# A change to a kernel

A Trainium2 kernel in raw Bass. Each change is traced through the code before it is run; then its result is given, and at the end why.

## The inputs

From the reference program:

~~~python
D_MODEL = 1024
BATCH = 1
SEQ = 256
DEPTH = 1
CHUNK = 64
PLE_DIM = 256
BRANCH_WIDTH = D_MODEL // 2
N_BRANCH = 4
SG_BLOCK = 128
SG_GROUPS = 4
SG_WIDTH = BRANCH_WIDTH
GLA_HEADS = 4
GLA_DK = 64
GLA_DV = BRANCH_WIDTH // GLA_HEADS
GLA_RANK = 16
GLA_TAU = 16.0
ATT_HEADS = 8
ATT_HD = BRANCH_WIDTH // ATT_HEADS
ATT_BAND = 9
MAX_REL = 256
REL_TABLE = CHUNK + MAX_REL
CONV_WIDTH = BRANCH_WIDTH
CONV_K = 31
D_FF = 4 * D_MODEL
EPS = 1e-6
NEG_INF = -1e30
IN_SPLITS = (SG_WIDTH, SG_WIDTH,
             GLA_HEADS * GLA_DK, GLA_HEADS * GLA_DK, GLA_HEADS * GLA_DV, GLA_HEADS * GLA_DV, GLA_RANK,
             ATT_HEADS * ATT_HD, ATT_HEADS * ATT_HD, ATT_HEADS * ATT_HD,
             CONV_WIDTH, CONV_WIDTH)
IN_COLS = 2 * SG_WIDTH + 2 * GLA_HEADS * GLA_DK + 2 * GLA_HEADS * GLA_DV + GLA_RANK + 3 * ATT_HEADS * ATT_HD + 2 * CONV_WIDTH
M_HEADS = 4
M_HEAD_DIM = 128
M_WIDTH = M_HEADS * M_HEAD_DIM
M_CONV = 4
M_CHUNK = 64
A_HEADS = 8
A_HEAD_DIM = 64
N_MOD = 6
def setup_inputs(seed=0):
    out = dict(first_inputs(seed))
    for name, value in second_inputs(seed + 1).items():
        if name != "x":
            out[name + "_2"] = value
    return out
def setup_inputs(seed=0):
    import zlib
    import numpy as np
    out = dict(_drawn_inputs(seed))
    spreads = {}
    factors = {'sg_ln_g': 4.262,
     'sg_ln_b': 8.0,
     'gla_b_a': 4.42,
     'gla_norm_g': 3.788,
     'conv_dw_b': 4.11,
     'conv_ln_g': 3.356,
     'conv_ln_b': 8.0,
     'b_gate': 8.0,
     'norm3_g': 8.0,
     'b_ple_gate': 8.0,
     'ada_b_2': 2.75,
     'norm1_g_2': 8.0,
     'norm2_g_2': 8.0,
     'normf_g_2': 26.611,
     'conv_b_2': 175.21,
     'm_norm_g_2': 31.552}
    for name, (base, spread) in spreads.items():
        noise = np.random.default_rng([zlib.crc32(name.encode()), seed]).standard_normal(out[name].shape)
        drawn = base * np.exp(spread * noise) if base else spread * noise
        out[name] = jnp.asarray(drawn.astype(out[name].dtype))
    for name, factor in factors.items():
        out[name] = (out[name] * factor).astype(out[name].dtype)
    return out
~~~

## The kernel

This version passes the check below. Parts that the changes do not touch are left out, as marked.

~~~python
from contextlib import ExitStack
import numpy as np
import concourse.bass as bass
from concourse import mybir
F32 = mybir.dt.float32
F32R = mybir.dt.float32r
I32 = mybir.dt.int32
ALU = mybir.AluOpType
ACT = mybir.ActivationFunctionType
AXX = mybir.AxisListType.X
D = 1024
T = 256
KD = 8
# ... lines 14 to 64 left out
NAMES = (["v", "gv", "ga", "gk", "cg", "ca", "u", "gq", "gr", "aq", "ak", "av",
          "gt0", "br0", "gt1", "br1", "gt2", "br2", "gt3", "br3", "wo", "ff1", "ff2", "ple", "pg",
          "mq0", "mq1", "mif", "mva", "mvb", "aqk", "av2", "mo", "gab", "pm", "pa", "wo2"]
         + [f"{a}{j}" for j in range(NF2 // 2) for a in ("zg", "zu")] + ["dn", "dy", "dz"])
# ... lines 69 to 71 left out
AFTER_VECTOR = ("br3", "wo", "ff2", "pa", "wo2", "dn", "dy", "dz") + tuple(f"zu{j}" for j in range(1, NF2 // 2))
ASIDE = {("gv", 1): 4, ("mva", 1): 4, ("zu1", 0): 6}
BESIDE = {"gk": (8, 16), "mva": (179, 8)}
def main_banks():
    out, n = {}, 0
    for name, (kind, w, lead, c0, m, K) in zip(NAMES, plan()):
        if name in ("ga", "mif"):
            continue
# ... lines 80 to 95 left out
    off, at = {}, 0
# ... lines 97 to 184 left out
TOK = (slice(0, 128), slice(128, 256))
XTILES = (slice(0, 1), slice(1, 4), slice(4, 8))
TAPS = [3] * 13 + [4] * 2 + [5] * 3 + [3, 2] + [1] * 10 + [2] * 7 + [3] * 11
class Signal:
    def __init__(self, h):
        self.h, self.n, self.value, self.fixed = h, 0, {}, False
    def up(self, *name, by=1):
        self.n += by
        for each in (name if isinstance(name[0], tuple) else (name,)):
            self.value[each] = self.n
        return self.h, by
    def at(self, *name):
        return self.h, self.value[name] if self.fixed else 0
# ... lines 198 to 201 left out
        self.engine, self.seen = engine, {}
    def wait_ge(self, h, value):
        if self.seen.get(h.name, 0) < value:
            self.seen[h.name] = value
            self.engine.wait_ge(h, value)
# ... lines 207 to 211 left out
def build(nc, A, out):
# ... lines 213 to 218 left out
    for name, after in STEPS.items():
# ... lines 220 to 228 left out
    with ctx:
# ... lines 230 to 232 left out
        def signals(names):
            of = [Signal(ctx.enter_context(nc.semaphore(name))) for name in names.split()]
            every.extend(of)
            return of
# ... lines 237 to 244 left out
        H = sb("H", [128, KD, T])
# ... lines 246 to 255 left out
        rbc, rbc2 = nrm[:, 3 * T:4 * T], nrm[:, 4 * T:5 * T]
        hv = [t512[i][:, j * T:(j + 1) * T] for i in range(2) for j in range(2)]
        banks = [ctx.enter_context(nc.psum_tensor(f"bank{i}", [128, 512], F32)) for i in range(8)]
# ... lines 259 to 351 left out
        a8r1 = sb("a8r1", [128, 2, T], F32, p3r)
        p3r.close()
        a8r = (a8r0, a8r1)
        p3g = ExitStack()
        gab = sb("gab", [128, 16, T], F32, p3g)
        p3g.close()
        p3.close()
        p4 = ExitStack()
        Uhi = sb("Uhi", [128, NF2, T], F32R, p4)
        Ulo = sb("Ulo", [128, NF2, T], F32R, p4)
        sg_ = sb("sg_", [128, 2, 512], F32, p4)
        p4.close()
        def col(name, i=0, p=slice(0, 128)):
            return cols[p, COFF[name] + i:COFF[name] + i + 1]
        def mat(name, n=128):
            return mats[:, MATS[name]:MATS[name] + n]
        ident = mat("I")
        pairv = lambda b: b[:, :].rearrange("p (j t) -> p j t", j=2)
        flat = lambda t, p: t[:, 2 * p:2 * p + 2, :].rearrange("p a t -> p (a t)")
        half = lambda j: slice(j * T, (j + 1) * T)
        TT = ((0, 0, 128), (1, 128, 384))
        pbuf = [(P1[:, 0, :], nrm[:, T:T + 384]), (P1[:, 1, :], nrm[:, T + 384:T + 768])]
        pbuf2 = [(P3[:, 0, 0, :], P3[:, 0, 1, :]), (P3[:, 1, 0, :], P3[:, 1, 1, :])]
        raw_in = signals(" ".join(f"raw{i}" for i in range(NRAW)))
        x_in = signals("x0 x1 x2")
        ar_in = signals("ar0 ar1 ar2 ar3")
        g1_in, cols_in, mats_in, bc1_in, sgw_in, wa2_in, tb_in, c_in, pos_in, pT_in, bc2_in, bg_in, stored = signals(
            "g1 cols_l mats_l bc1_l sgw_l wa2_l tb_l c_l pos_l pT_l bc2_l bg_l stored")
        hi, lo_v, mm, drained_s, drained_v = signals("hi lo_v mm drained_s drained_v")
        sq, added, summed, root, rstd = signals("sq added summed root rstd")
        ones_v, pad_g, sgm_g, tbm_g, mpad_g = signals("ones_v pad_g sgm_g tbm_g mpad_g")
        xh_s, xh_v = signals("xh_s xh_v")
        xa_m, xa_s, xa_v = signals("xa_m xa_s xa_v")
        xb_m, xb_s, xb_v = signals("xb_m xb_s xb_v")
        x4_m, x4_s, x4_v = signals("x4_m x4_s x4_v")
        ga_s, ga_v = signals("gain_s gain_v")
        ah_s, ah_v = signals("ahead_s ahead_v")
        xf_s, xf_v, xu_m, xu_s, xu_v = signals("xf_s xf_v xu_m xu_s xu_v")
        emb_s, emb_v, emb_m = signals("emb_s emb_v emb_m")
        conv_v, conv_s, conv_pe = signals("conv_v conv_s conv_pe")
        sg_v, sg_s, sg_pe = signals("sg_v sg_s sg_pe")
        gla_v, gla_s, gla_pe = signals("gla_v gla_s gla_pe")
        att_v, att_s, att_pe = signals("att_v att_s att_pe")
        att2_v, att2_s, att2_pe = signals("att2_v att2_s att2_pe")
        gate_s, merge_v, merge_s = signals("gate_s merge_v merge_s")
        res_v, trig_v, trig_s = signals("res_v trig_v trig_s")
        ada_v, ada_s, ada_pe, red_v, mod_v, mod_s = signals("ada_v ada_s ada_pe red_v mod_v mod_s")
        r2_v, aw_v, aw_pe, aw_s, rb_v = signals("r2_v aw_v aw_pe aw_s rb_v")
        shift_s, shift_v, mqk_v, mqk_s = signals("shift_s shift_v mqk_v mqk_s")
        fin_v, fin_s, ifg_v, ifg_s, ifg_pe = signals("fin_v fin_s ifg_v ifg_s ifg_pe")
# ... lines 402 to 408 stand in the diff
                return raw_s.rearrange("p (k c) -> p k c", k=8)[:, :, 0:n], to[:, :, T:T + n]
            k = 4 * (s - first - 1)
            return raw_s.rearrange("p (k c) -> p k c", k=4), to[:, k:k + 4, 0:T]
        def beside(s):
            for name, (first, n) in BESIDE.items():
                if first <= s < first + 3:
                    return name
        joined = {"gk": (Ghi, Glo), "mva": (shifted[:, 0, :, :], shifted[:, 1, :, :])}
        def landed(s):
            return raw_in[s % NRAW].at(s)
        def low(s):
            return lo_v.at(s)
        main = {of: banks[n] for of, n in main_banks().items()}
        def drained(name, p):
            return (drained_s if drained_s.has(name, p) else drained_v).at(name, p)
        def sync_program(sp):
            w = Waiting(sp)
            def load_slab(s):
                if s >= NRAW:
                    w.wait_ge(*hi.at(s - NRAW))
                    w.wait_ge(*low(s - NRAW))
                sp.dma_start(raw[:, s % NRAW, :], A["stream"][s]).then_inc(*raw_in[s % NRAW].up(s, by=16))
            def fetch(n):
                if n < NADA:
                    if n >= 4:
                        w.wait_ge(*ada_v.at(n - 4))
                    else:
                        w.wait_ge(*gla_s.at("hi", 3))
                        w.wait_ge(*gla_v.at("lo", 3))
                        w.wait_ge(*gla_pe.at("o", 1))
                    sp.dma_start(arows[:, n % 4, :],
                                 A["ada"][n // 8, 16 * (n % 8):16 * (n % 8) + 16, :].rearrange("i (g c) -> (i g) c", g=8)
                                 ).then_inc(*ar_in[n % 4].up(n, by=16))
            def ada():
                fetch(0)
                fetch(1)
                fetch(2)
                for n in range(NADA):
                    fetch(n + 3)
                    yield
            def rope():
                for n, p in enumerate(ROPE):
                    w.wait_ge(*drained("aqk", p))
                    if n >= 2:
                        w.wait_ge(*rope_v.at("done", ROPE[n - 2]))
                    for q in range(4):
                        to, of = slice(32 * q, 32 * q + 32), slice(32 * (q ^ 1), 32 * (q ^ 1) + 32)
                        sp.dma_start(a8r[n % 2][to, :, :], a8[of, 2 * p:2 * p + 2, :]
                                     ).then_inc(*turn_in[n % 2].up(p, by=16))
                    yield
            tasks = {"ada": ada(), "rope": rope()}
            for q, c in enumerate(XTILES):
                sp.dma_start(H[:, c, :], A["xT"][:, c, :]).then_inc(*x_in[q].up("in", by=16))
                load_slab(q)
            load_slab(3)
            sp.dma_start(cols[:, 8:NCOL], A["cols"][:, 8:NCOL]).then_inc(*cols_in.up("in", by=16))
            load_slab(4)
            load_slab(5)
            sp.dma_start(mats[:, :], A["mats"]).then_inc(*mats_in.up("in", by=16))
            load_slab(6)
            for name in NAMES:
                if name == "gt1":
                    w.wait_ge(*gla_pe.at("o", 1))
                    w.wait_ge(*gla_v.at("lo", 3))
                    at = COFF["c"]
                    for g in range(8):
                        sp.dma_start(csil[g::8, :].rearrange("i (q k) -> i q k", k=8),
                                     A["cols"][:, at:at + 8].rearrange("(q i) k -> i q k", i=16)
                                     ).then_inc(*c_in.up("in", by=16))
                if name == "gq":
                    sp.dma_start(TB[:, :, :], A["TB"]).then_inc(*tb_in.up("in", by=16))
                if name == "ff1":
                    w.wait_ge(*mm.at("wo", 3))
                    sp.dma_start(posi, A["pos"]).then_inc(*pos_in.up("in", by=16))
                    sp.dma_start(pT, A["pT"]).then_inc(*pT_in.up("in", by=16))
                if name == "mq0":
                    w.wait_ge(*mm.at("pg", 3))
                    w.wait_ge(*aw_v.at(3))
                    at = COFF["bmi"]
                    sp.dma_start(bgates[:, :], A["cols"][0:8, at:at + 1].rearrange("c o -> o c").broadcast_to([128, 8]),
                                 allow_slow_non_contiguous=True
                                 ).then_inc(*bg_in.up("in", by=16))
                    sp.dma_start(bc2[:, :], A["bc2"]).then_inc(*bc2_in.up("in", by=16))
                for what, n in EVENTS[name]:
                    if what == "pair":
                        continue
                    for s in ((7, 8) if n == 1 else (n + 7,)):
                        if n >= 1 and n == int(n) and s < NS:
                            load_slab(int(s))
                    for task in sp_steps.get(n, ()):
                        if task in tasks:
                            next(tasks[task], None)
                    if n == 7:
# ... lines 502 to 513 stand in the diff
                pe.matmul(banks[b][:, 0:128], ones[:, :], mats[:, 0:128], start=True, stop=True)
            def between():
                for b in BETWEEN.values():
                    plain(b)
                    yield
            def total(tag, b):
                w.wait_ge(*ones_v.at("set"))
                w.wait_ge(*added.at(tag, 3))
                pe.matmul(banks[b][:, 0:T], ones[:, :], acc, start=True, stop=True).then_inc(*summed.up(tag))
            def r1():
                w.wait_ge(*ones_v.at("set"))
                w.wait_ge(*added.at("r1", 4))
                for tt in range(2):
                    i = pe.matmul(banks[5][:, tt:tt + 1], t512[0][:, tt * 128:tt * 128 + 128], ones[:, 0:1],
                                  start=True, stop=True)
                i.then_inc(*summed.up("r1c"))
                pe.matmul(banks[3][:, 0:T], ones[:, :], t512[0][:, 0:T], start=True, stop=True
                          ).then_inc(*summed.up("r1"))
                yield
            def conv():
                w.wait_ge(*att_v.at("lo", 3))
                for n, tag in enumerate(("mean", "var")):
                    w.wait_ge(*conv_v.at("sum", tag))
                    pe.matmul(banks[3][:, 0:T], ones[:, :], scr[:, n * 512:n * 512 + T], start=True, stop=True
                              ).then_inc(*conv_pe.up(tag))
                    yield
            def ga():
                w.wait_ge(*mats_in.at("in"))
                for tt in range(2):
                    w.wait_ge(*ga_s.at("rows", tt))
                    i = pe.transpose(banks[6][0:16, tt * 128:tt * 128 + 128], gat[:, tt, :], ident)
                i.then_inc(*gla_pe.up("ga"))
                yield
            def sg():
                for gp in range(2):
                    b = banks[(4, 7)[gp]]
                    w.wait_ge(*sgm_g.at("set"))
                    w.wait_ge(*sg_v.at("done", 1))
                    w.wait_ge(*drained("gv", 1))
                    for j in range(2):
                        g = 2 * gp + j
                        for n in range(2):
                            i = pe.matmul(b[:, j * 256 + n * 128:j * 256 + n * 128 + 128],
                                          vt[:, n, g * 128:(g + 1) * 128], sgw[:, g, :], start=True, stop=True)
                    i.then_inc(*sg_pe.up(gp))
                    yield
            def gla():
                w.wait_ge(*drained_v.at("ga", 0))
                w.wait_ge(*wa2_in.at("in"))
                for tt in range(2):
                    i = pe.matmul(banks[5][:, tt * 256:(tt + 1) * 256], aT[0:16, tt * 128:(tt + 1) * 128], wa2[:, :],
# ... lines 565 to 581 left out
                for c in range(4):
                    tt, ps = c // 2, slice(64 * (c % 2), 64 * (c % 2) + 64)
# ... lines 584 to 593 left out
                for pr in range(2):
                    for c in range(4):
                        at = slice(pr * 256 + c * 64, pr * 256 + c * 64 + 64)
                        for hf in range(2):
                            hs = slice(64 * hf, 64 * hf + 64)
# ... lines 599 to 610 left out
            def att():
                for hp in range(4):
                    for hf in range(2):
                        hs = slice(64 * hf, 64 * hf + 64)
# ... lines 615 to 626 left out
                    for hf in range(2):
                        b, sp = banks[6 + hf], pbuf[hf][0]
# ... lines 629 to 631 left out
                        for j in range(3):
                            i = pe.transpose(b[:, j * 128:(j + 1) * 128], sp[:, j * 128:(j + 1) * 128], ident)
# ... lines 634 to 678 left out
            def mlstm():
                for hp in range(2):
# ... lines 681 to 706 left out
                    for i in range(2):
                        h, b = 2 * hp + i, banks[3 + i]
                        vs = slice(h * 128, (h + 1) * 128)
# ... lines 710 to 721 left out
            def att2():
                for hp in range(4):
                    w.wait_ge(*rope_v.at("done", hp // 2))
                    w.wait_ge(*rope_v.at("done", 2 + hp // 2))
                    for hf in range(2):
                        hs = slice(64 * hf, 64 * hf + 64)
# ... lines 728 to 734 left out
                    for hf in range(2):
                        b, sp = banks[5 + hf], pbuf2[hf][0]
                        w.wait_ge(*att2_v.at("w", hp, hf))
                        for j in range(3):
                            i = pe.transpose(b[:, j * 128:(j + 1) * 128], sp[:, j * 128:(j + 1) * 128], ident)
# ... lines 740 to 762 left out
            def ready(name, k):
# ... lines 764 to 825 left out
                if name in ("dn", "dy", "dz"):
# ... lines 827 to 847 left out
            def weights(n=1):
# ... lines 849 to 854 left out
                at = slice(o * 128, (o + n) * 128)
# ... lines 856 to 860 left out
            def first_product(name):
# ... lines 862 to 864 left out
                ts = [slice(tt * 128, (tt + 1) * 128) for tt in range(2)]
                for k in range(K):
                    s, o = u // SLAB, u % SLAB
                    at = slice(o * 128, o * 128 + m)
# ... lines 869 to 890 left out
            for name in NAMES[1:]:
                kind, _, _, _, m, K = PLAN[name]
                if name in ("ga", "mif"):
                    u += SLAB
                    tick()
                    continue
                if kind == "T":
                    bs = [bank(name, tt) for tt in range(2)]
                    for k in range(K):
# ... lines 900 to 906 left out
                        for tt in range(2):
                            o, ts, last = bs[tt][:, 0:m], slice(tt * 128, (tt + 1) * 128), k == K - 1
# ... lines 909 to 918 left out
                    continue
# ... lines 920 to 952 left out
                if name == "dz":
                    w.wait_ge(*added.at("r5", 6))
                    for h in range(2):
                        pe.matmul(banks[3 + h][:, 0:1], acc[:, TOK[h]], ones[:, 0:1], start=True, stop=False)
# ... lines 957 to 960 left out
                    for h in range(2):
                        w.wait_ge(*rstd.at("r5", h))
                        pe.matmul(banks[5 + h][:, 0:128], ones[:, :], t512[0][:, TOK[h]], start=True, stop=True
                                  ).then_inc(*spread_pe.up(h))
        def vector_program(v):
# ... lines 966 to 993 left out
            def split_x(gain, rb, m_, s_, v_, hi_, lo_):
                for k in range(10):
                    if k < 8:
                        if k >= 4:
                            w.wait_ge(*v_.at(k - 4))
                        v.scalar_tensor_tensor(out=hv[k % 4], in0=H[:, k, :], scalar=gain(k), in1=rb,
# ... lines 1000 to 1006 left out
            def split_shifted(gain, shift, rb, m_, s_, v_):
                def rest(k):
# ... lines 1009 to 1012 left out
                def scaled(k):
                    if k >= 4:
                        w.wait_ge(*v_.at(k - 4))
                    v.scalar_tensor_tensor(out=hv[k % 4], in0=H[:, k, :], scalar=gain(k), in1=rb,
# ... lines 1017 to 1023 left out
                rest(0)
                rest(1)
                scaled(4)
                rest(2)
                yield
                scaled(5)
                rest(3)
                scaled(6)
                rest(4)
                yield
                scaled(7)
                rest(5)
                yield
                rest(6)
                rest(7)
# ... lines 1039 to 1136 left out
            def gla():
# ... lines 1138 to 1155 left out
                for c in range(4):
# ... lines 1157 to 1161 left out
                    for pr in range(2):
                        for hf in range(2):
                            hs = slice(64 * hf, 64 * hf + 64)
# ... lines 1165 to 1287 left out
            def sums():
                w.wait_ge(*ada_pe.at("turned"))
                by = mod[:, :].rearrange("p (g j) -> p j g", g=8)
                for b, j, n in ((6, 0, 4), (7, 4, 2)):
                    i = v.tensor_reduce(by[:, j:j + n, :], banks[b][:, 0:128 * n].rearrange(
# ... lines 1293 to 1308 left out
            def r2():
# ... lines 1310 to 1317 left out
                v.tensor_tensor(rbc2, rbc, rbc, ALU.mult).then_inc(*r2_v.up("sq"))
                yield
            def xb():
                w.wait_ge(*rb_v.at("rb"))
                yield from split_shifted(lambda k: modg[:, k:k + 1], lambda k: mod[:, k:k + 1], rbc2, xb_m, xb_s, xb_v)
# ... lines 1323 to 1341 left out
            def final():
                w.wait_ge(*rstd.at("A"))
                for k in range(8):
                    v.scalar_tensor_tensor(out=H[:, k, :], in0=H[:, k, :], scalar=col("fg", k), in1=rbc,
# ... lines 1346 to 1507 left out
            def scaled_low(k, g, hi_, lo_, tile=None):
                return v.scalar_tensor_tensor(out=lo_[:, k, 0:T], in0=H[:, k if tile is None else tile, :], scalar=g,
# ... lines 1510 to 1558 left out
            def low_z(q):
                at = slice(2 * (q % 2), 2 * (q % 2) + 2)
# ... lines 1561 to 1567 left out
            def fin_b(p):
# ... lines 1569 to 1572 left out
                for j in range(2):
                    v.tensor_tensor(mpad[:, 2 * p + j, 3:3 + T], bs[j][:, 0:T], rbc2, ALU.mult
# ... lines 1575 to 1587 left out
            def fin_zu():
# ... lines 1589 to 1600 left out
                w.wait_ge(*zg_s.at("g0"))
# ... lines 1602 to 1604 left out
                i.then_inc(*zg_v.up(0))
# ... lines 1606 to 1612 left out
            def after_pair(name, p, b):
                pair = slice(2 * p, 2 * p + 2)
# ... lines 1615 to 1622 left out
                elif name == "wo":
                    w.wait_ge(*mm.at(name, p))
                    v.tensor_tensor(H[:, pair, :], pairv(b), H[:, pair, :], ALU.add).then_inc(*drained_v.up((name, p)))
# ... lines 1626 to 1633 left out
                elif name == "ff2":
                    w.wait_ge(*mm.at(name, p))
                    w.wait_ge(*r2_v.at("sq"))
                    for j in range(2):
                        i = v.tensor_tensor(ftmp[:, half(j)], b[:, half(j)], rbc2, ALU.mult)
                    i.then_inc(*drained_v.up((name, p)))
                    w.wait_ge(*drained_v.at(name, p))
                    v.tensor_tensor(H[:, pair, :], H[:, pair, :], ftmp[:, :].rearrange("p (j t) -> p j t", j=2), ALU.add
# ... lines 1642 to 1644 left out
                elif name == "pg":
# ... lines 1646 to 1651 left out
                    if p == 3:
# ... lines 1653 to 1656 left out
                        for j in range(2):
                            w.wait_ge(*emb_m.at(p, j))
                            v.tensor_tensor(H[:, 6 + j, :], H[:, 6 + j, :], ple[:, 6 + j, :], ALU.add
# ... lines 1660 to 1668 left out
                    v.tensor_tensor(H[:, pair, :], H[:, pair, :], ple[:, pair, :], ALU.add).then_inc(*res_v.up(name, p))
                elif (name, p) == ("mq0", 0):
                    w.wait_ge(*aw_s.at("root"))
                    v.reciprocal(rbc2, std).then_inc(*rb_v.up("rb"))
                elif name in ("mva", "mvb"):
                    w.wait_ge(*mm.at(name, p))
                    w.wait_ge(*bc2_in.at("in"))
                    at = slice(0, T) if name == "mva" else slice(T, 2 * T)
# ... lines 1677 to 1697 left out
                elif name in ("wo2", "dn"):
                    w.wait_ge(*mm.at(name, p))
                    at = 16 if name == "wo2" else 40
                    for j in range(2):
                        k = 2 * p + j
                        i = v.scalar_tensor_tensor(out=H[:, k, :], in0=b[:, half(j)], scalar=mod[:, at + k:at + k + 1],
                                                   in1=H[:, k, :], op0=ALU.mult, op1=ALU.add)
                    i.then_inc(*drained_v.up((name, p)))
                    if name == "wo2":
                        ahead("wo2", p, lambda k: modg[:, 8 + k:9 + k], hi0, lo0)
                        add_squares("r4", p, t512[0])
                    else:
                        add_squares("r5", p, t512[p % 2])
                elif name == "dy":
                    w.wait_ge(*mm.at(name, p))
                    v.scalar_tensor_tensor(out=H[:, 6, :], in0=b[:, 0:T], scalar=mod[:, 46:47], in1=H[:, 6, :],
                                           op0=ALU.mult, op1=ALU.add).then_inc(*drained_v.up((name, p)))
                    w.wait_ge(*sq.at("r5", 6))
                    w.wait_ge(*added.at("r5", 2))
                    v.tensor_tensor(acc, acc, t512[1][:, 0:T], ALU.add).then_inc(*added.up("r5", 6))
                elif name == "dz":
                    w.wait_ge(*mm.at(name, p))
                    for h in range(2):
                        v.scalar_tensor_tensor(out=H[:, 7, TOK[h]], in0=b[:, TOK[h]], scalar=mod[:, 47:48],
                                               in1=H[:, 7, TOK[h]], op0=ALU.mult, op1=ALU.add
                                               ).then_inc(*drained_v.up(name, p, h))
                elif (name, p) == ("zg0", 0):
                    reciprocal("r4", rbc)
                elif name[:2] == "zu" and name != "zu0":
                    j = int(name[2:])
                    w.wait_ge(*mm.at(name, p))
                    w.wait_ge(*drained("zg%d" % j, 0))
                    v.tensor_tensor(sg_[:, j % 2, :], b[:, :], sg_[:, j % 2, :], ALU.mult
                                    ).then_inc(*drained_v.up((name, p)))
                    low_u(j)
            def after(name):
                if name == "ff1":
                    w.wait_ge(*emb_s.at("hi"))
                    v.tensor_tensor(Blo[:, :, :], pT, Bhi[:, :, :].bitcast(F32), ALU.subtract).then_inc(*emb_v.up("lo"))
                if name == "ple":
                    reciprocal("r3", rbc)
                    shift("pg", mod[:, 0:8], hib, lob)
                if name == "pa":
                    shift("wo2", mod[:, 24:32], hi0, lo0)
                if name == "dz":
                    for h in range(2):
                        w.wait_ge(*root.at("r5", h))
                        v.reciprocal(rbc[:, h:h + 1], std[:, h:h + 1]).then_inc(*rstd.up("r5r", h))
                        w.wait_ge(*rstd.at("r5r", h))
                        v.tensor_scalar(t512[0][:, TOK[h]], ident, rbc[:, h:h + 1], None, ALU.mult
                                        ).then_inc(*rstd.up("r5", h))
                    for h in range(2):
                        w.wait_ge(*fg_s.at("dy"))
                        w.wait_ge(*spread_pe.at(h))
# ... lines 1752 to 1757 stand in the diff
                                            ).then_inc(*out_v.up(h, q))
            v.memset(ones[:, :], 1.0).then_inc(*ones_v.up("set"))
            w.wait_ge(*g1_in.at("in"))
            def first_low(k):
                w.wait_ge(*x_in[(k > 0) + (k > 3)].at("in"))
                w.wait_ge(*xh_s.at(k))
                scaled_low(k % 4, col("n1g", k), Yhi[1 + k // 4], Ylo[1 + k // 4], k).then_inc(*xh_v.up(k))
            for q in range(2):
                first_low(q)
                c = slice(q * 512, q * 512 + 512)
                w.wait_ge(*hi.at("half", q))
                v.tensor_tensor(wlo[:, 0, c], raw[:, 0, c], whi[:, 0, c].bitcast(F32), ALU.subtract
                                ).then_inc(*lo_v.up(("half", q), (q - 1,)))
            for s in range(1, 4):
                first_low(2 * s)
                first_low(2 * s + 1)
                low_part(s)
            w.wait_ge(*sq.at("r1", 1))
            v.tensor_tensor(t512[0][:, :], t512[0][:, :], t512[1][:, :], ALU.add).then_inc(*added.up("r1", 1))
            w.wait_ge(*sq.at("r1", 3))
            v.tensor_tensor(scr[:, 0:512], scr[:, 0:512], scr[:, 512:1024], ALU.add).then_inc(*added.up("r1", 2))
            w.wait_ge(*added.at("r1", 2))
            v.tensor_tensor(t512[0][:, :], t512[0][:, :], scr[:, 0:512], ALU.add).then_inc(*added.up("r1", 3))
            w.wait_ge(*added.at("r1", 3))
            v.tensor_tensor(t512[0][:, 0:T], t512[0][:, 0:T], t512[0][:, T:2 * T], ALU.add).then_inc(*added.up("r1", 4))
            for name in NAMES:
                for what, n in EVENTS[name]:
                    if what == "pair":
                        if (name, n) in ENDS and ENDS[name, n] >= 1 and name != "pg" and (name, n) not in (("br3", 3), ("pa", 3)):
                            low_part(ENDS[name, n] + 3)
                        after_pair(name, n, main[name, n])
                        continue
                    if n == int(n) and n >= 1 and n != LATE:
                        low_part(int(n) + 3)
                    for task in v_steps.get(n, ()):
                        if task in tasks:
                            next(tasks[task], None)
                    if n == LATE:
                        low_part(int(n) + 3)
                after(name)
        def scalar_program(a):
            w = Waiting(a)
            highs = set()
            def high_part(s):
                if s >= NS or s in highs:
                    return
                highs.add(s)
                w.wait_ge(*landed(s))
                if s >= NHL:
                    w.wait_ge(*mm.at("slab", s - NHL))
                if name := beside(s):
                    x, y = narrow(name, s, raw[:, s % NRAW, :], joined[name][0])
                    a.activation(y, x, ACT.Copy).then_inc(*hi.up(s))
                    return
                a.activation(whi[:, s % NHL, :], raw[:, s % NRAW, :], ACT.Copy).then_inc(*hi.up(s))
            def square(tag, p, t):
                a.activation(t, H[:, 2 * p:2 * p + 2, :], ACT.Square).then_inc(*sq.up((tag, p)))
# ... lines 1815 to 1818 left out
            def split_x(m_, s_, hi_):
                for k in range(8):
                    w.wait_ge(*m_.at(k))
                    a.activation(hi_(k), hv[k % 4], ACT.Copy).then_inc(*s_.up(k))
# ... lines 1823 to 1845 left out
            def conv():
                w.wait_ge(*conv_pe.at("mean"))
                a.activation(cg[:, 0, :], banks[3][:, 0:T], ACT.Copy, scale=1.0 / 512).then_inc(*conv_s.up("mu"))
# ... lines 1849 to 1856 left out
                for ct in range(4):
# ... lines 1858 to 1861 left out
                    a.activation(Yhi[0][:, ct, :], ypad[:, ct, 0:T], ACT.Copy).then_inc(*conv_s.up("hi", ct))
                    yield
            def sg():
# ... lines 1865 to 1872 left out
                for gp in range(2):
                    w.wait_ge(*sg_v.at("mul", gp))
                    a.activation(flat(Yhi[0], gp), scr[:, gp * 512:(gp + 1) * 512], ACT.Copy
                                 ).then_inc(*sg_s.up("hi", gp))
                    yield
            def gla():
# ... lines 1879 to 1892 left out
                for hf in range(2):
# ... lines 1894 to 1901 left out
                    for pr in range(2):
                        h = 2 * pr + hf
                        w.wait_ge(*gla_v.at("w", h))
                        a.activation(Yhi[2][:, h, :], gr[:, h, :], ACT.Copy).then_inc(*gla_s.up("hi", h))
# ... lines 1906 to 1915 left out
            def turned(hp, bank0, buf, s_, pe_):
                for hf in range(2):
# ... lines 1918 to 1920 left out
                    a.activation(buf[hf][1], banks[bank0 + hf][:, 0:384], ACT.Copy).then_inc(*s_.up("p", hp, hf))
            def att():
                for hp in range(4):
# ... lines 1924 to 1928 left out
                    a.activation(Yhi[1][:, hp, :], banks[3][:, 0:T], ACT.Copy).then_inc(*att_s.up("hi", hp))
                    yield
            def att2():
                for hp in range(4):
# ... lines 1933 to 1942 left out
                    a.activation(Yahi[:, hp, :], t, ACT.Copy).then_inc(*att2_s.up("hi", hp))
                    yield
            def trig():
                for dst, shift, name in ((sinT, 0.0, "sin"), (cosT, float(np.float32(np.pi / 2)), "cos")):
                    w.wait_ge(*trig_v.at("angle", shift))
                    for q in range(4):
                        r = slice(32 * q, 32 * q + 32)
# ... lines 1950 to 1965 left out
            def emb():
                for p in range(4):
# ... lines 1968 to 1971 left out
                    for j in range(2):
                        i = a.activation(araw[:, p % 2, 512 + j * T:512 + (j + 1) * T], H[:, 2 * p + j, :], ACT.Square,
# ... lines 1974 to 2003 left out
            def mlstm():
                for hp in range(2):
# ... lines 2006 to 2014 left out
                    for i in range(2):
                        w.wait_ge(*ml_pe.at("t", hp, i))
                        a.activation(Wt[:, i, :], banks[3 + i][:, 0:384], ACT.Copy).then_inc(*ml_s.up("p", hp, i))
# ... lines 2018 to 2027 left out
                    for i in range(2):
                        h = 2 * hp + i
                        w.wait_ge(*ml_v.at("y", h))
                        a.activation(Ymhi[:, h, :], hsc[:, i, 1, :], ACT.Copy).then_inc(*ml_s.up("hi", h))
# ... lines 2032 to 2053 left out
            def zfin():
# ... lines 2055 to 2058 left out
                i.then_inc(*zg_s.up("g0"))
                yield
                w.wait_ge(*zg_v.at(0))
                a.activation(flat(Uhi, 0), sg_[:, 0, :], ACT.Copy).then_inc(*xu_s.up(0))
# ... lines 2063 to 2066 left out
            def gain(tag, p, of):
                w.wait_ge(*(drained_v if tag == "wo" else res_v).at(tag, p))
                for k in (2 * p, 2 * p + 1):
                    a.activation(Ahi[:, k, :], H[:, k, :], ACT.Copy, scale=col(of, k)).then_inc(*ga_s.up((tag, k)))
            def ahead(tag, p, g, hi_):
# ... lines 2072 to 2074 left out
                for k in (2 * p, 2 * p + 1):
                    if (tag, p) == ("pg", 3):
                        w.wait_ge(*res_v.at(tag, p, k - 6))
                    a.activation(hi_[:, k, 0:T], H[:, k, :], ACT.Copy, scale=g(k)).then_inc(*ah_s.up((tag, k)))
            def shift(tag, src, hi_):
                for c in (T, T + 1):
                    a.activation(hi_[:, :, c], src, ACT.Copy).then_inc(*shift_s.up(tag, c))
# ... lines 2082 to 2097 left out
            def after_pair(name, p, b):
                pair = slice(2 * p, 2 * p + 2)
# ... lines 2100 to 2103 left out
                elif name == "gk":
                    rows(name, p, gk[:, p, :], ACT.Copy)
                elif name == "gv":
                    rows(name, p, gv[:, p, :], ACT.Copy)
                elif name == "gq":
                    copied(name, p, b[:, :], gq[:, :, :], ACT.Copy, scale=0.125)
                elif name == "gr":
                    copied(name, p, b[:, :], gr[:, pair, :], ACT.Silu)
                elif name == "aq":
                    copied(name, p, b[:, :], aq[:, pair, :], ACT.Copy, scale=0.125)
                elif name == "ak":
                    copied(name, p, b[:, :], ak[:, pair, :], ACT.Copy)
                elif name == "av":
                    copied(name, p, b[:, :], av[:, p, :], ACT.Copy)
# ... lines 2118 to 2124 left out
                elif name == "br3":
                    q = slice(2 * (p % 2), 2 * (p % 2) + 2)
                    if p == 3:
                        for j in range(2):
                            w.wait_ge(*merge_v.at(name, p, j))
                            a.activation(Zhi[1][:, 2 + j, :], merged[:, 6 + j, :], ACT.Copy).then_inc(*merge_s.up(p, j))
                        return
                    w.wait_ge(*merge_v.at(name, p))
                    a.activation(Zhi[p // 2][:, q, :], merged[:, pair, :], ACT.Copy).then_inc(*merge_s.up(p))
# ... lines 2134 to 2138 left out
                elif name == "ff1":
# ... lines 2140 to 2148 left out
                    a.activation(flat(Fhi, p), t[:, :], ACT.Copy).then_inc(*xf_s.up(p))
# ... lines 2150 to 2154 left out
                elif name == "ple":
                    w.wait_ge(*emb_v.at("lo"))
                    copied(name, p, b[:, :], ple[:, pair, :], ACT.Copy)
# ... lines 2158 to 2174 left out
                elif name == "av2":
                    copied(name, p, b[:, :], av2[:, p, :], ACT.Copy)
# ... lines 2177 to 2180 left out
                elif name == "pa":
                    w.wait_ge(*merge2_v.at(p))
                    a.activation(Mhi[:, pair, :], mg2[:, pair, :], ACT.Copy).then_inc(*merge2_s.up(p))
# ... lines 2184 to 2198 left out
                elif name[:2] == "zu" and name != "zu0":
                    j = int(name[2:])
                    w.wait_ge(*drained_v.at(name, p))
                    a.activation(flat(Uhi, j), sg_[:, j % 2, :], ACT.Copy).then_inc(*xu_s.up(j))
                elif name == "dn":
                    if p == 0:
                        a.activation(spare, ones[:, 0:1], ACT.Sqrt)
                    if p >= 2:
                        w.wait_ge(*added.at("r5", p - 2))
                    w.wait_ge(*drained_v.at(name, p))
                    square("r5", p, t512[p % 2][:, :])
                    w.wait_ge(*sq.at("r5", p))
                    for k in (2 * p, 2 * p + 1):
                        i = a.activation(H[:, k, :], H[:, k, :], ACT.Copy, scale=col("mfg", k))
                    i.then_inc(*fg_s.up(p))
                elif name == "dy":
                    w.wait_ge(*added.at("r5", 1))
                    w.wait_ge(*drained_v.at(name, p))
                    a.activation(t512[1][:, half(0)], H[:, 6, :], ACT.Square).then_inc(*sq.up("r5", 6))
                    w.wait_ge(*sq.at("r5", 6))
                    a.activation(H[:, 6, :], H[:, 6, :], ACT.Copy, scale=col("mfg", 6)).then_inc(*fg_s.up("dy"))
                elif name == "dz":
                    for h in range(2):
                        w.wait_ge(*drained_v.at(name, p, h))
                        a.activation(t512[1][:, T + 128 * h:T + 128 * h + 128], H[:, 7, TOK[h]], ACT.Square
                                     ).then_inc(*sq.up("r5", 7, h))
            def after(name):
                if name[:2] == "gt":
                    w.wait_ge(*drained_s.at(name, 3))
                    for p in range(2):
                        g = gates[:, 4 * p:4 * p + 4, :]
                        a.activation(g, g, ACT.Sigmoid).then_inc(*gate_s.up(name[2], p))
                if name == "ff1":
                    w.wait_ge(*pT_in.at("in"))
                    a.activation(Bhi[:, :, :], pT, ACT.Copy).then_inc(*emb_s.up("hi"))
                if name == "ple":
                    w.wait_ge(*rstd.at("r2"))
                    square_root("r3", 3)
                    w.wait_ge(*mod_v.at("mod"))
                    shift("pg", mod[:, 0:8], hib)
                if name == "mo":
                    w.wait_ge(*drained_s.at(name, 1))
                    a.activation(mo[:, :, :], mo[:, :, :], ACT.Sigmoid).then_inc(*mo_s.up("mo"))
                if name == "pa":
                    w.wait_ge(*merge2_v.at("lo", 3))
                    shift("wo2", mod[:, 24:32], hi0)
                if name == "dz":
                    for h in range(2):
                        w.wait_ge(*summed.at("r5", h))
                        a.activation(std[:, h:h + 1], banks[3 + h][:, 0:1], ACT.Sqrt, scale=1.0 / D, bias=col("eps")
# ... lines 2249 to 2254 stand in the diff
                             ).then_inc(*xh_s.up(k))
            a.dma_start(cols[:, 0:8], A["cols"][:, 0:8]).then_inc(*g1_in.up("in", by=16))
            w.wait_ge(*ones_v.at("set"))
            a.activation(spare, ones[:, 0:1], ACT.Copy)
            w.wait_ge(*g1_in.at("in"))
            for q in range(2):
                first_high(q)
                c = slice(q * 512, q * 512 + 512)
                w.wait_ge(*landed(0))
                a.activation(whi[:, 0, c], raw[:, 0, c], ACT.Copy).then_inc(*hi.up(("half", q), (q - 1,)))
            for s in range(1, 4):
                first_high(2 * s)
                first_high(2 * s + 1)
                high_part(s)
            for p, t in enumerate((t512[0][:, :], t512[1][:, :], scr[:, 0:512], scr[:, 512:1024])):
                square("r1", p, t)
            for name in NAMES:
                for what, n in EVENTS[name]:
                    if what == "pair":
                        if name in AFTER_VECTOR and (name, n) in ENDS:
                            high_part(ENDS[name, n] + 4)
                        after_pair(name, n, main[name, n])
                        continue
                    if n == int(n):
                        high_part(int(n) + 4)
                    for task in s_steps.get(n, ()):
                        if task in tasks:
                            next(tasks[task], None)
                after(name)
        def gpsimd_program(g):
            w = Waiting(g)
            g.memset(ypad[:, :, 0:30], 0.0).then_inc(*pad_g.up("set"))
            w.wait_ge(*pad_g.at("set"))
            w.wait_ge(*sgw_in.at("in"))
            g.memset(sgw[64:128, :, 0:64], 0.0).then_inc(*sgm_g.up("set"))
            w.wait_ge(*sgm_g.at("set"))
            w.wait_ge(*tb_in.at("in"))
            g.memset(TB[0:64, :, 64:128], NEG).then_inc(*tbm_g.up("first"))
            w.wait_ge(*tbm_g.at("first"))
            g.memset(TB[0:64, :, 320:384], NEG).then_inc(*tbm_g.up("set"))
            w.wait_ge(*tbm_g.at("set"))
# ... lines 2296 to 2301 stand in the diff
            program(Silent())
        for signal in every:
            signal.n, signal.fixed = 0, True
        for program, engine in programs:
            program(engine)
def _cols_of(v):
    v = np.asarray(v).reshape(-1)
    return v.reshape(-1, 128).T
def _arrays(x):
    f = np.float32
    out = {}
    parts = []
    for kind, w, lead, c0, m, k in plan():
        a = np.asarray(x[w])[lead]
        n = m * 128 if kind == "F" else m
        end = LIMIT.get((w, c0), c0 + n)
        a = a[:, c0:end]
        if a.shape[1] < n:
            a = np.concatenate([a, np.zeros((a.shape[0], n - a.shape[1]), f)], axis=1)
        assert a.shape == (128 * k, n), (w, c0, a.shape, k, n)
        if kind == "F":
            j = min(m, 2)
            parts.append(a.reshape(k, 128, m // j, j, 128).transpose(1, 2, 0, 3, 4).reshape(128, -1))
        else:
            parts.append(a.reshape(k, 128, n).transpose(1, 0, 2).reshape(128, -1))
    ns = n_slabs()
    pad = ns * SLAB * 128 - sum(p.shape[1] for p in parts)
    parts.append(np.zeros((128, pad), f))
    s = np.concatenate(parts, axis=1)
    out["stream"] = np.ascontiguousarray(s.reshape(128, ns, SLAB * 128).transpose(1, 0, 2))
    off, n = columns()
    c = np.zeros((128, n), f)
    def put(name, v):
        c[:, off[name]:off[name] + v.shape[1]] = v
    put("n1g", _cols_of(x["norm1_g"]))
    put("n2g", _cols_of(x["norm2_g"]))
    put("n3g", _cols_of(x["norm3_g"]))
    put("fg", _cols_of(x["final_g"]))
    put("m1g", _cols_of(x["norm1_g_2"]))
    put("m2g", _cols_of(x["norm2_g_2"]))
    put("mfg", _cols_of(x["normf_g_2"]))
    put("bgate", _cols_of(x["b_gate"]))
    put("bple", _cols_of(x["b_ple_gate"]))
    put("clg", _cols_of(x["conv_ln_g"]))
    put("clb", _cols_of(x["conv_ln_b"]))
    put("cb", _cols_of(x["conv_dw_b"]))
    put("cw", np.asarray(x["conv_dw_w"])[0].reshape(31, 4, 128).transpose(2, 1, 0).reshape(128, 124))
    put("glag", _cols_of(x["gla_norm_g"]))
    b = np.asarray(x["b_in_2"])[0]
    c[0:8, off["bmi"]] = b[2048:2056]
# ... lines 2352 to 2388 left out
    out["bc1"] = np.ascontiguousarray(np.broadcast_to(bc[None, :], (128, 1792)))
    out["bc2"] = np.ascontiguousarray(np.broadcast_to(b[None, 1024:1536], (128, 512)))
    out["pos"] = np.ascontiguousarray(np.broadcast_to(np.asarray(x["positions_2"]).astype(np.int32), (128, T)))
# ... lines 2392 to 2416 left out
~~~

## The check

Each version is built for the chip and then run in the instruction-level simulator with its race detector on. The run must end, and the outputs must be finite and agree with the reference within bounds. A version can fail by a data race, a semaphore race, a deadlock, NaN or inf, wrong values, a read of memory that it has not written, or a refusal by the build. The simulator fills memory that was never written with NaN and refuses most reads of bytes that still belong to an earlier tile.

## Change 1, to the kernel above

~~~diff
--- before.py
+++ after.py
@@ -402,7 +402,7 @@
         ml_v, ml_s, ml_pe, rope_v = signals("ml_v ml_s ml_pe rope_v")
         turn_in = signals("turn0 turn1")
         mo_s, gab_s, merge2_v, merge2_s = signals("mo_s gab_s merge2_v merge2_s")
-        zg_v, zg_s, fg_s, out_v, spread_pe = signals("zg_v zg_s fg_s out_v spread_pe")
+        zg_v, zg_s, fg_s, out_v, out_g, spread_pe = signals("zg_v zg_s fg_s out_v out_g spread_pe")
         def narrow(name, s, raw_s, to):
             first, n = BESIDE[name]
             if s == first:
@@ -502,12 +502,11 @@
                         sp.dma_start(bc1[:, :], A["bc1"]).then_inc(*bc1_in.up("in", by=16))
                         sp.dma_start(sgw[:, :, :], A["sgw"]).then_inc(*sgw_in.up("in", by=16))
                         sp.dma_start(wa2[:, :], A["wa2"]).then_inc(*wa2_in.up("in", by=16))
-            for h in range(2):
-                for q in range(2):
-                    at = slice(4 * q, 4 * q + 4)
-                    w.wait_ge(*out_v.at(h, q))
-                    sp.dma_start(out[:, at, TOK[h]], H[:, at, TOK[h]]).then_inc(*stored.up(h, q, by=16))
-            w.wait_ge(*stored.at(1, 1))
+            for h, q in ((0, 0), (0, 1), (1, 1), (1, 0)):
+                at = slice(4 * q, 4 * q + 4)
+                w.wait_ge(*(out_g.at("rest") if (h, q) == (1, 1) else out_v.at(h, q)))
+                sp.dma_start(out[:, at, TOK[h]], H[:, at, TOK[h]]).then_inc(*stored.up(h, q, by=16))
+            w.wait_ge(*stored.at(1, 0))
         def tensor_program(pe):
             w = Waiting(pe)
             def plain(b):
@@ -1752,6 +1751,10 @@
                         for q in range(2):
                             if q:
                                 w.wait_ge(*fg_s.at("dz"))
+                                if h:
+                                    continue
+                            elif h:
+                                w.wait_ge(*fg_s.at("spread"))
                             at = slice(4 * q, 4 * q + 4)
                             v.tensor_tensor(H[:, at, TOK[h]], H[:, at, TOK[h]],
                                             banks[5 + h][:, 0:128].unsqueeze(1).broadcast_to([128, 4, 128]), ALU.mult
@@ -2249,6 +2252,8 @@
                                      ).then_inc(*root.up("r5", h))
                     w.wait_ge(*sq.at("r5", 7, 1))
                     a.activation(H[:, 7, :], H[:, 7, :], ACT.Copy, scale=col("mfg", 7)).then_inc(*fg_s.up("dz"))
+                    w.wait_ge(*spread_pe.at(1))
+                    a.activation(rbc2[:, 0:128], banks[6][:, 0:128], ACT.Copy).then_inc(*fg_s.up("spread"))
             def first_high(k):
                 w.wait_ge(*x_in[(k > 0) + (k > 3)].at("in"))
                 a.activation(Yhi[1 + k // 4][:, k % 4, :], H[:, k, :], ACT.Copy, scale=col("n1g", k)
@@ -2296,6 +2301,11 @@
             w.wait_ge(*mm.at("pg", 3))
             w.wait_ge(*aw_v.at(3))
             g.memset(mpad[:, :, 0:3], 0.0).then_inc(*mpad_g.up("set"))
+            w.wait_ge(*fg_s.at("dz"))
+            w.wait_ge(*fg_s.at("spread"))
+            g.tensor_tensor(H[:, 4:8, TOK[1]], H[:, 4:8, TOK[1]],
+                            rbc2[:, 0:128].unsqueeze(1).broadcast_to([128, 4, 128]), ALU.mult
+                            ).then_inc(*out_g.up("rest"))
         programs = ((sync_program, nc.sync), (tensor_program, nc.tensor), (vector_program, nc.vector),
                     (scalar_program, nc.scalar), (gpsimd_program, nc.gpsimd))
         for program, _ in programs:
~~~

### Trace

1. The diff, hunk by hunk.
- Hunk 1 adds the semaphore `out_g`.
- Hunk 2 (sync) reorders the four stores to (0,0), (0,1), (1,1), (1,0). Store (1,1) waits on `out_g.at("rest")`, and the final wait becomes `stored.at(1, 0)`.
- Hunk 3 (vector) skips the multiply for h=1, q=1 and adds `fg_s.at("spread")` before h=1, q=0. It touches `H`, `banks[6]` and `out_v`.
- Hunk 4 (scalar) adds a wait on `spread_pe.at(1)` and a copy of `banks[6][:, 0:128]` into `rbc2[:, 0:128]`, raising `fg_s` as "spread".
- Hunk 5 (gpsimd) adds waits on `fg_s` "dz" and "spread", and a multiply of `H[:, 4:8, TOK[1]]` by `rbc2[:, 0:128]` broadcast, raising `out_g`.

2. Semaphore values. `fg_s` is raised only by scalar activations. The "dz" branch adds the squares of k=6 and k=7 separately, so "dn" covers pairs 0..2: `fg_s.up(p)` gives 1, 2, 3, "dy" gives 4, "dz" gives 5 and "spread" gives 6. `EVENTS` is left out; the ordering of these names holds whatever the pair count. `out_v` goes (0,0)=1, (0,1)=2, (1,0)=3. `out_g` "rest"=1. `stored` goes 16, 32, 48, 64 in the new issue order. Is `out_v.at(1, 1)`, which no longer exists, ever evaluated? The conditional expression picks `out_g.at("rest")` for (1,1), so the missing key is not looked up. The new gpsimd program names resolve because a silent pass fills `value` before `fixed` is set.

3. Final wait. `stored.at(1, 0)` is 64, since (1,0) is now the last `up`. The Trainium skill, "DMA: Bandwidth & Descriptors", warns that when DMAs in flight share one semaphore, an intermediate count can be met by a later DMA's increments. The value 64 is the total of all four increments, so only all four stores together can meet it.

4. PSUM bank 6. The writer is `pe.matmul(banks[5 + h][:, 0:128], ...).then_inc(*spread_pe.up(h))` with h=1, which writes all 128 partitions and 128 columns. The scalar copy waits on `spread_pe.at(1)` = 2, attached to that matmul. Could scalar and vector read bank 6 together? The Trainium skill, "PSUM — Partial Sum Buffer", states that two engines on one bank and quadrant collide even when both only read. Vector trips:
- h=0, q=0 and q=1 read bank 5 while scalar may be reading bank 6; these are different banks.
- h=1, q=0 passes `elif h: w.wait_ge(*fg_s.at("spread"))` (6) before reading bank 6, which is after the copy completes.
- h=1, q=1 reaches `continue` with no instruction.
The added `elif h` wait is the line that keeps the two readers apart.

5. Scalar neighbours. The preceding activation rewrites `H[:, 7, :]`, and the ones before it read `banks[3 + h]` and write `std`. The new copy reads bank 6 and writes `nrm[:, 1024:1152]` (`rbc2 = nrm[:, 4 * T:5 * T]`), so there is no overlap with them. An fp32 PSUM read and an SBUF write are legal on the scalar engine.

6. Earlier users of the `rbc2` bytes. Could an old reader still be pending when scalar overwrites them? The printed users are vector instructions: the `r2` square, the "ff2" multiplies, `v.reciprocal(rbc2, std)` at "mq0", `xb` and `fin_b`. There are also aliases: `pbuf[1][1] = nrm[:, T + 384:T + 768]` is columns 640..1023, which ends just short of 1024, and `rbc` is 768..1023. The "dz" writes to `rbc[:, h:h + 1]` land at 768 and 769, outside the copy. The copy follows `spread_pe` 2, which follows `rstd.at("r5", 1)`, raised by the vector `tensor_scalar` in `after("dz")`. Between the "mq0" stage and that point the vector engine waits on its own later results many times, for example `rstd.at("r5r", h)`. The results of `fin_b` and `xb` were also consumed by matmuls whose outputs lead to "dz". Other users of `rbc2` in omitted lines cannot be checked; none appears in the printed tail. The chain `rstd` → `spread_pe` orders the overwrite.

7. GpSimd read of `rbc2[:, 0:128]`. The writer is the new scalar copy, and `w.wait_ge(*fg_s.at("spread"))` stands directly before the multiply. All 128 columns on all 128 partitions are written before they are read.

8. GpSimd read and write of `H[:, 4:8, TOK[1]]`. The last writers are the scalar gains:
- k=4 and k=5 in "dn" p=2 (`fg_s` 3 is attached to the k=5 activation; k=4 is issued just before it on the same engine).
- k=6 at `fg_s` 4.
- k=7 at `fg_s` 5.
The waits for 5 and 6 cover these counts, and the increments all come from one strict-FIFO queue. The vector writes to `H[:, 7, TOK[h]]` precede the squares through `drained_v.at(name, p, h)`, and the squares precede the gain through `sq.at("r5", 7, 1)`. Scalar reads of k=4..6 precede their gains through `sq` waits. Concurrent vector work writes `H[:, 0:4, TOK[1]]` and `H[:, 4:8, TOK[0]]`, which are disjoint bytes. The stores in flight read (0,0) and (0,1), tokens 0..127, also disjoint.

9. Operand legality on GpSimd. That engine cannot touch PSUM, and the three operands are `H`, `H` and `nrm`, all SBUF. The shapes are [128, 4, 128] for out and in0, and a stride-0 view of [128, 4, 128] for in1; partitions come from dim 0 in each, starting at 0. The previous Pool instruction, `g.memset(mpad[:, :, 0:3], 0.0)`, touches other bytes and is far earlier. Sharing the port with vector only blocks one engine for a time. The allocation of `nrm` is left out; its printed uses treat it as plain fp32.

10. Deadlock. The chain runs: scalar `root` r5 h → vector `rstd` r5 h → PE `spread_pe` h → scalar "spread" → vector (1,0) and gpsimd → sync. Does PE's spread matmul need anything after scalar's new wait? It needs only `rstd.at("r5", h)`, which vector raises in the first loop of `after("dz")`, before any `fg_s` "spread" wait. Both `root` increments and "dz" come before scalar's new wait. Gpsimd's earlier waits (`mm.at("pg", 3)`, `aw_v.at(3)`) are long met. The graph has no cycle.

11. Removed block. The skipped vector multiply takes no wait with it, because `fg_s.at("dz")` still executes before `continue`. Store (1,1) waits on `out_g` 1, and store (1,0) waits on `out_v` 3, each raised by the instruction that wrote its bytes.

12. Values. Quarter (1,1) is multiplied by an fp32 copy of the same bank-6 values, in fp32 on GpSimd. Each of the four quarters is scaled once and stored once.

13. Weighing. No fault was found that follows from the printed lines. The riskiest new access is scalar's read of bank 6 beside vector's read of it, closed by `w.wait_ge(*fg_s.at("spread"))` in the `elif h` branch. Next is the overwrite of `rbc2`, closed by `w.wait_ge(*spread_pe.at(1))`. The version is expected to pass.

Verdict before the run: it passes the check (chance of passing: 85 in 100).

### Result

The version passed the check. It also gave the right result on a Trainium2 chip.

## Why change 1 passed

A near version failed with a data race:

~~~text
PsumBankConflict: PSUM bank conflict (core 0): Activation READ(bank5) and the earlier DVE READ(bank5) both use PSUM bank 5, partitions 0-31, and nothing orders them: the earlier instruction is DVE instruction #1158 and engine Activation is only synchronized with DVE instructions through #1155.
Prior Instruction I-11879 : DVE TensorTensor wait:S[spread_pe]>=1 out=[dt.float32@H_set:[[2048, 128], [256, 4], [1, 128]]] in=[dt.float32@H_set:[[2048, 128], [256, 4], [1, 128]], dt.float32@bank5_set:[[512, 128], [0, 4], [1, 128]]] op=AluOpType.mult  update:S[out_v]++1
[cut]
~~~

From that version to this one:

~~~diff
--- before.py
+++ after.py
@@ -503,9 +503,9 @@
                         sp.dma_start(sgw[:, :, :], A["sgw"]).then_inc(*sgw_in.up("in", by=16))
                         sp.dma_start(wa2[:, :], A["wa2"]).then_inc(*wa2_in.up("in", by=16))
-            for h, q in ((0, 0), (1, 0), (0, 1), (1, 1)):
+            for h, q in ((0, 0), (0, 1), (1, 1), (1, 0)):
                 at = slice(4 * q, 4 * q + 4)
-                w.wait_ge(*(out_g.at("rest") if (h, q) == (0, 1) else out_v.at(h, q)))
+                w.wait_ge(*(out_g.at("rest") if (h, q) == (1, 1) else out_v.at(h, q)))
                 sp.dma_start(out[:, at, TOK[h]], H[:, at, TOK[h]]).then_inc(*stored.up(h, q, by=16))
-            w.wait_ge(*stored.at(1, 1))
+            w.wait_ge(*stored.at(1, 0))
         def tensor_program(pe):
             w = Waiting(pe)
@@ -1752,6 +1752,8 @@
                             if q:
                                 w.wait_ge(*fg_s.at("dz"))
-                                if h == 0:
+                                if h:
                                     continue
+                            elif h:
+                                w.wait_ge(*fg_s.at("spread"))
                             at = slice(4 * q, 4 * q + 4)
                             v.tensor_tensor(H[:, at, TOK[h]], H[:, at, TOK[h]],
@@ -2251,6 +2253,6 @@
                     w.wait_ge(*sq.at("r5", 7, 1))
                     a.activation(H[:, 7, :], H[:, 7, :], ACT.Copy, scale=col("mfg", 7)).then_inc(*fg_s.up("dz"))
-                    w.wait_ge(*spread_pe.at(0))
-                    a.activation(rbc2[:, 0:128], banks[5][:, 0:128], ACT.Copy).then_inc(*fg_s.up("spread"))
+                    w.wait_ge(*spread_pe.at(1))
+                    a.activation(rbc2[:, 0:128], banks[6][:, 0:128], ACT.Copy).then_inc(*fg_s.up("spread"))
             def first_high(k):
                 w.wait_ge(*x_in[(k > 0) + (k > 3)].at("in"))
@@ -2302,5 +2304,5 @@
             w.wait_ge(*fg_s.at("dz"))
             w.wait_ge(*fg_s.at("spread"))
-            g.tensor_tensor(H[:, 4:8, TOK[0]], H[:, 4:8, TOK[0]],
+            g.tensor_tensor(H[:, 4:8, TOK[1]], H[:, 4:8, TOK[1]],
                             rbc2[:, 0:128].unsqueeze(1).broadcast_to([128, 4, 128]), ALU.mult
                             ).then_inc(*out_g.up("rest"))
~~~

The riskiest place is the PSUM bank that holds the spread norm factor, which this change gives a second reader. The deciding rule is in the Trainium skill, "PSUM — Partial Sum Buffer": two engines on one bank and quadrant collide even when both only read. The message applies the same rule.

In the near version, the scalar copy of `banks[5][:, 0:128]` waited on `spread_pe.at(0)`. The vector multiply for h=0, q=0 read bank 5 after the same count. The message names that multiply, I-11879, with `wait:S[spread_pe]>=1`. The Activation instruction is cut off, but it is likely the copy. Both engines were ordered after the matmul, and neither after the other: Activation was synchronized with DVE through #1155, and the read was #1158.

This version moves the copy to `banks[6]` and adds `elif h: w.wait_ge(*fg_s.at("spread"))`. Vector's single remaining read of bank 6, at h=1, q=0, therefore follows the copy's completion, while its h=0 trips use bank 5. Moving the bank without that wait would likely give the same conflict on bank 6 (not run). In the kernel before the change, these printed tail lines had vector as the sole reader of banks 5 and 6 after the spread matmuls.

The trace in hindsight. One sentence of step 2 is false: it puts the squares of k=6 and k=7 both in the "dz" branch, but scalar squares k=6 in "dy" and only k=7 in "dz". The order of the `fg_s` names that it draws does not change. Step 4 decided it, naming the read-against-read collision and the `elif h` wait. The recounts hold: columns 640..1023 and 1024..1151, and `stored` at 64. Step 2's `fg_s` values 1 to 6 rested on left-out `EVENTS` lines, step 6 on unseen users of `rbc2`, and step 9 on the unseen allocation of `nrm`. Step 8 covered the k=4 gain by the k=5 increment through a "strict-FIFO queue", which is a statement about the queue rather than about completion. The check found no race at these places, and the build and the chip run accepted the GpSimd broadcast operand.

To carry over. When a change adds a scalar read of a PSUM bank that vector also reads, check for a wait between the two readers themselves. Both waiting on the producing matmul does not order them.
